# A change to a kernel

A Trainium2 kernel in raw Bass. Each change is traced through the code before it is run; then its result is given, and at the end why.

## The inputs

From the reference program:

~~~python
D_MODEL = 1024
BATCH = 1
SEQ = 512
DEPTH = 1
DEC_BATCH = 8
DEC_SEQ = 8
PAST_LEN = 1024
PAGE_SIZE = 128
HEAD_DIM = 64
ATTN_HEADS = 8
DILATED_GROUPS = ((128, 1), (512, 4), (2048, 16))
N_GROUPS = 3
ATTN_WIDTH = ATTN_HEADS * HEAD_DIM
RWKV_HEADS = 8
RWKV_WIDTH = RWKV_HEADS * HEAD_DIM
DECAY_LORA = 64
ICLR_LORA = 64
GATE_LORA = 128
D_FF = 2816
Q_BLOCK = 128
RMS_EPS = 1e-6
LN_X_EPS = 64e-5
ATTN_COLS = N_GROUPS * 3 * ATTN_WIDTH
SHIFT_SPLITS = (RWKV_WIDTH, 2 * RWKV_WIDTH, 3 * RWKV_WIDTH, 3 * RWKV_WIDTH + DECAY_LORA, 3 * RWKV_WIDTH + DECAY_LORA + ICLR_LORA)
SHIFT_COLS = 3 * RWKV_WIDTH + DECAY_LORA + ICLR_LORA + GATE_LORA
GATE_COLS = 2 * D_MODEL
IN_COLS = ATTN_COLS + SHIFT_COLS + GATE_COLS
kernel_name = 'hybrid_dilated_rwkv7_decoder_step'
~~~

The reference program's inputs, by name, type and shape:

~~~text
x_prompt: float32 [1, 512, 1024]
x_sample: float32 [8, 8, 1024]
cache_kv_w128: float32 [1, 8, 128, 2, 8, 64]
cache_kv_w512: float32 [1, 8, 512, 2, 8, 64]
cache_kv_w2048: float32 [1, 8, 1024, 2, 8, 64]
state_wkv: float32 [1, 8, 8, 64, 64]
state_shift: float32 [1, 8, 1792]
ffn1_norm: float32 [1, 1024]
ffn1_w_gate: float32 [1, 1024, 2816]
ffn1_w_up: float32 [1, 1024, 2816]
ffn1_w_down: float32 [1, 2816, 1024]
mix_norm: float32 [1, 1024]
w_in: float32 [1, 1024, 8448]
attn_q_norm: float32 [1, 3, 64]
attn_k_norm: float32 [1, 3, 64]
rwkv_mu: float32 [1, 1792]
rwkv_w0: float32 [1, 512]
rwkv_w_lora_up: float32 [1, 64, 512]
rwkv_a0: float32 [1, 512]
rwkv_a_lora_up: float32 [1, 64, 512]
rwkv_g_lora_up: float32 [1, 128, 512]
rwkv_k_k: float32 [1, 512]
rwkv_k_a: float32 [1, 512]
rwkv_r_k: float32 [1, 8, 64]
rwkv_ln_gain: float32 [1, 512]
rwkv_ln_bias: float32 [1, 512]
w_branch_attn: float32 [1, 512, 1024]
w_branch_rwkv: float32 [1, 512, 1024]
w_out: float32 [1, 1024, 1024]
ffn2_norm: float32 [1, 1024]
ffn2_w_gate: float32 [1, 1024, 2816]
ffn2_w_up: float32 [1, 1024, 2816]
ffn2_w_down: float32 [1, 2816, 1024]
~~~

## The kernel

This version passes the check below. Parts that the changes do not touch are left out, as marked.

~~~python
from contextlib import ExitStack
import numpy as np
import concourse.bass as bass
from concourse import mybir
F32 = mybir.dt.float32
F32R = mybir.dt.float32r
ALU = mybir.AluOpType
ACT = mybir.ActivationFunctionType
AX = mybir.AxisListType
D, FF = 1024, 2816
SEQ, DB, DS = 512, 8, 8
NS = DB * DS
# ... lines 13 to 18 left out
DH = 64
# ... lines 20 to 23 left out
C0 = float(np.exp(-0.5))
CH = 64
NCH = SEQ // CH
# ... lines 27 to 34 left out
_n = 0
for _name, _w in (("g1", 8), ("gm", 8), ("g2", 8), ("mu", 14), ("w0", 4), ("a0", 4), ("kk", 4), ("ka", 4), ("rk", 4),
                  ("lng", 4), ("lnb", 4), ("qg", 3), ("kg", 3), ("slp", 8), ("sls", 4), ("eps", 3), ("lnc", 4)):
    COLS[_name] = _n
    _n += _w
# ... lines 40 to 47 stand in the diff
NCONST = _n
CFIRST = 3 * 128
XL = KD // 2
PIECE = (15, 18, 16)
N_PIECE = 8 + 28 + 64
QKV_ORDER = ((0, 0), (0, 1), (1, 2), (2, 2), (1, 0), (1, 1), (2, 0), (2, 1), (0, 2))
WARM = 3
FILL = {"norm": 5, "tokens": (10, 1, 0, 0), "bonus": 0, "level": (1, 1, 1, 1, 0), "mv": 2, "xk": 2, "chunk": (1, 1, 1, 1, 1, 1, 1, 1)}
LEVELS = ("m4", "m8", "m16", "m32", "m64")
NMASK = 512 + NKEY
def constants():
    c = np.zeros((128, NCONST), np.float32)
# ... lines 60 to 65 stand in the diff
    put("ones", np.ones((128, 128)))
# ... lines 67 to 77 stand in the diff
    put("IU8", (t // DS == s // DS) & (t <= s))
    put("seq", (np.arange(64)[:, None] // DS == np.arange(8)[None, :]))
    reset = np.ones(NT)
    reset[0:SEQ:CH] = 0
    reset[SEQ::DS] = 0
    put("reset", np.broadcast_to(reset, (128, NT)))
    m = np.zeros((128, NMASK), np.float32)
    def negdist(dist, ok):
        return np.where(ok, -dist, NEG)
    res, sub = np.arange(128)[:, None] // 32, np.arange(128)[:, None] % 32
    key = np.arange(32)[None, :]
# ... lines 89 to 93 left out
    key = np.arange(128)[None, :]
# ... lines 95 to 97 left out
    row = np.arange(128)
    b, tt = (row // 16)[:, None], (row % 8)[:, None]
    o = 512
    for g in range(3):
# ... lines 102 to 104 left out
        kb, kt = (np.arange(64) // 8)[None, :], (np.arange(64) % 8)[None, :]
# ... lines 106 to 108 left out
def sample_positions(g):
    p = np.arange(PASTS[g])
# ... lines 111 to 113 left out
        self.eng, self.sem, self.base, self.k = eng, sem, 0, 0
# ... lines 115 to 129 left out
def build(nc, t):
    ctx = ExitStack()
    sems = {}
    def sem(name):
        if name not in sems:
            sems[name] = ctx.enter_context(nc.semaphore(name))
        return sems[name]
    def sb(c, name, shape, dt=F32):
        return c.enter_context(nc.sbuf_tensor(name, shape, dt))
    with ctx:
# ... lines 140 to 145 left out
        ps = ctx.enter_context(nc.psum_tensor("ps", [128, 8, 512], F32))
# ... lines 147 to 149 left out
        def K(name, rows=128):
            o, w = KCOL[name]
            return con[0:rows, o:o + w]
# ... lines 153 to 167 left out
        with ExitStack() as c:
            LR, LM, ZZ, XX, XT = ([sb(c, "%s%d" % (n, h), [128, 512]) for h in range(2)]
# ... lines 170 to 175 left out
            FM = sb(c, "fm", [128, 5, NT])
            KA, BH, KH, RH, UV = (FM[:, i] for i in range(5))
            TOK = sb(c, "tok", [128, 4, 4, 128])
            MV, W1 = sb(c, "mv", [128, 4, 128]), sb(c, "w1", [128, 4, 128])
            XK, UU = sb(c, "xk", [128, 512]), sb(c, "uu", [128, 4, 128])
            ST, XTK, GG = sb(c, "st", [128, NCH + 1, DH]), sb(c, "xtk", [128, 4, 128]), sb(c, "gg", [128, 2, 4, 128])
# ... lines 182 to 209 left out
        SLR, SLM, SZZ, SXX, SXT, SNK, SMK, SNB, SMV, SW1 = (a[0:64, :] for a in (
            LR[0], LM[0], ZZ[0], XX[0], XT[0], LM[1], ZZ[1], LR[1], XX[1], XT[1]))
        SUU = flat(W1)[0:64]
        TOS = [a[0:64, 0:512] for a in (CC, CX, EM, EP)]
        SPREAD = [[a[0:64, 0:512] for a in p] for p in ((UR, UK), (PR[0], PR[1]))]
        SXK, SU0 = XK[:, 0:256], SW[:, 0:256]
        SST = TOK[:, :, :, :].rearrange("p a t n -> p a (t n)")
# ... lines 217 to 227 left out
        def split_hi(act, P, par_, words):
# ... lines 229 to 231 left out
            nc.scalar.activation(w_hi[par_][:, 0:words], w_raw[par_][:, 0:words], ACT.Copy).then_inc(hi_done, 1)
# ... lines 233 to 248 left out
        def three_pass(par_, a_hi, a_lo, k0, nk, b, ready=None):
            for k in range(nk):
                if ready is not None and k >= ready[2]:
# ... lines 252 to 257 left out
        def keep_warm(bank, n):
            for _ in range(n):
                nc.tensor.matmul(ps[0:64, bank, 0:128], K("ident")[:, 0:64], K("ones"), start=True, stop=True)
# ... lines 261 to 290 left out
                last = nc.tensor.matmul(ps[:, 4 + c, 0:HC], K("ones"), SQ[m][q][:, c * HC:(c + 1) * HC], start=start, stop=stop)
            last.then_inc(sem("sq_summed"), 1)
        def units_and_squares(pe, m, P0, one):
# ... lines 294 to 296 left out
            with pe.Fori(1, 4) as j:
# ... lines 298 to 302 left out
        def splits_and_squares(act, m, P0, words):
# ... lines 304 to 309 left out
            with act.Fori(1, 3) as j:
# ... lines 311 to 321 left out
        def norm_act(act, own, m):
# ... lines 323 to 327 left out
            for k in range(KD):
                act.wait_ge(sem("hf_ready"), 8 * m + k + 1)
                nc.scalar.activation(h_hi[:, k, :], hf[k % 2][:, :], ACT.Copy).then_inc(sem("h_hi_ready"), 1)
# ... lines 331 to 350 left out
        def ffn_pe(pe, f, P0):
            def up(half, j0):
                with pe.Fori(j0, HALF) as j:
                    P = P0 + 15 * half + j
                    unit(pe, P, 0)
                    unit(pe, P, 1)
            def down(half):
                first = P0 + 15 * half + HALF
                done = HALF * (2 * f + half)
# ... lines 360 to 363 left out
                if (f, half) == (0, 1):
                    units_and_squares(pe, 1, first, one)
                else:
                    with pe.Fori(0, 4) as j:
# ... lines 368 to 375 left out
        def ffn_act(act, f, P0):
            def pair(P, j, words):
# ... lines 378 to 383 left out
                nc.scalar.activation(g_hi[:, j, :], gt[:, :], ACT.Copy).then_inc(sem("g_hi_ready"), 1)
                act.drain()
            def up(half):
                with act.Fori(0, HALF - 1) as j:
                    pair(P0 + 15 * half + j, j, W8)
                pair(P0 + 15 * half + HALF - 1, HALF - 1, W11)
            def down(half):
                first = P0 + 15 * half + HALF
                with act.Fori(1, 4) as j:
# ... lines 393 to 401 left out
            else:
                with act.Fori(0, 2) as half:
                    up(half)
                    down(half)
        def ffn_dve(dve, f, P0):
            with dve.Fori(0, 2) as half:
                with dve.Fori(0, HALF) as j:
                    P, G = P0 + 15 * half + j, HALF * (2 * f + half) + j
# ... lines 410 to 418 left out
                with dve.Fori(0, 4) as j:
                    P = P0 + 15 * half + HALF + j
                    for q in range(2):
                        dve.wait_ge(unit_done, 2 * P + q + 1)
                        dve.wait_ge(evac[q], P)
                        nc.vector.scalar_tensor_tensor(two(x[:, 2 * j + q, :]), bank2(2 * q), 0.5, two(x[:, 2 * j + q, :]),
                                                       ALU.mult, ALU.add).then_inc(evac[q], 1)
                        dve.drain()
        def ffn_pool(pool, P0):
            with pool.Fori(0, 2) as half:
                with pool.Fori(0, HALF) as j:
                    for q in range(2):
                        split_lo(pool, P0 + 15 * half + j, q, W8)
                with pool.Fori(0, 4) as j:
                    for q in range(2):
                        split_lo(pool, P0 + 15 * half + HALF + j, q, W11)
# ... lines 435 to 438 left out
        def ffn_sp(sp, P0, w8_0, w11_0):
            def some(half, j0, j1, down):
                def one(j):
                    for q in range(2):
                        if down:
                            load_unit(sp, P0 + 15 * half + HALF + j, q, t["w11"][w11_0 + 8 * half + 2 * j + q], W11)
                        else:
                            load_unit(sp, P0 + 15 * half + j, q, t["w8"][w8_0 + 22 * half + 2 * j + q], W8)
                    if down:
                        copy_cache(sp, 0 if P0 == 0 else 1, 4 * half + j)
                    else:
                        copy_cache(sp, 2, (-1 if P0 == 0 else 21) + 11 * half + j)
                with sp.Fori(j0, j1) as j:
# ... lines 452 to 459 left out
            else:
                with sp.Fori(0, 2) as half:
                    some(half, 0, HALF, False)
                    some(half, 0, 4, True)
# ... lines 464 to 473 left out
        def rows_of(h):
            return slice(64 * h, 64 * h + 64)
        def tile_of(a, T, h):
            return a[64 * h:64 * h + 64, T * 128:(T + 1) * 128]
        def rwkv_pe(pe):
# ... lines 479 to 485 stand in the diff
                        unit(pe, P, q)
                    filled = 0
                    def fill(slices):
                        nonlocal filled
                        for _ in range(slices):
                            P, q = gate_units((cc, c2))[filled // KD]
# ... lines 492 to 498 left out
                    pe.wait_ge(sem("lora_w%d" % c2), 16 * (cc + 1))
# ... lines 500 to 508 left out
                    for c in range(2):
                        last = nc.tensor.matmul(ps[:, 6 + c, 0:HC], K("bones"), TT[:, c * HC:(c + 1) * HC], start=True, stop=True)
                    last.then_inc(sem("kk_norm"), 1)
                    for a, arr, need in ((0, KA, 1), (1, BH, 2), (2, KH, 3), (3, UV, 4)):
# ... lines 513 to 516 left out
                        for T in range(4):
                            last = nc.tensor.transpose(ps[:, 4 + a, T * 128:(T + 1) * 128], arr[:, T * 128:(T + 1) * 128], K("ident"))
# ... lines 519 to 522 left out
                    for c in range(2):
                        last = nc.tensor.matmul(ps[:, 4 + c, 0:HC], K("bones"), TT[:, c * HC:(c + 1) * HC], start=True, stop=True)
# ... lines 525 to 538 left out
                    def read(n, h):
                        kind, a, d = counts[n]
                        if kind == "A":
                            pe.wait_ge(sem("mat_a%d" % h), N_A * ct + a)
                        else:
# ... lines 544 to 560 stand in the diff
                        for h in range(2):
                            bank_free(n, h)
                            if lv == 0:
                                pe.wait_ge(sem("inv_init%d" % h), ct + 1)
                            else:
                                read(n - 1, h)
                                pe.wait_ge(sem("lm_ready%d" % h), 4 * ct + lv)
                            product(n, h, cols(LM[h]), cols(XT[h]))
                        if lv < 4:
                            for h in range(2):
                                read(n, h)
                                bank_free(n + 1, h)
                                product(n + 1, h, cols(ZZ[h]), cols(XX[h]))
                            for h in range(2):
                                bank_free(n + 2, h)
                                product(n + 2, h, cols(XX[h]), cols(ZZ[h]))
                            n += 3
                        else:
                            for h in range(2):
                                read(n, h)
                                bank_free(n + 1, h)
                                product(n + 1, h, cols(XX[h]), cols(ZZ[h]))
                            n += 2
# ... lines 584 to 616 stand in the diff
                    for T in range(4):
                        for e in range(2):
                            tok = slice(64 * e, 64 * e + 64)
# ... lines 620 to 628 stand in the diff
                            for h in range(2):
                                o = ps[rows_of(h), IN_BANK[e], 64 * T:64 * T + 64]
                                nc.tensor.matmul(o, TOK[rows, 2, T, rows_of(h)], TOK[rows, 3, T, rows_of(h)], start=(T == 0),
                                                 stop=False, skip_group_check=True)
                                last = nc.tensor.matmul(o, TOK[rows, 1, T, rows_of(h)], W1[rows, T, rows_of(h)], start=False, stop=False,
# ... lines 634 to 637 left out
                    for ch in range(1, NCH):
                        e, T = ch % 2, ch // 2
                        pe.wait_ge(sem("st_ready"), 1 + NCH * ct + ch)
                        nc.tensor.matmul(ps[:, IN_BANK[e], 64 * T:64 * T + 64], GG[:, e, T, :], ST[:, ch, :], start=False, stop=True,
                                         skip_group_check=True).then_inc(sem("ds_done"), 1)
                        if ch == 1:
                            for h in range(2):
                                rows = rows_of(h)
                                for k in range(4):
                                    nc.tensor.matmul(ps[rows, 5, k * 128:(k + 1) * 128], TOK[:, 3, k, rows],
                                                     LM[h][:, k * 128:(k + 1) * 128], start=(k == 0), stop=False, skip_group_check=True)
                        for h in range(2):
# ... lines 650 to 662 stand in the diff
                        pe.wait_ge(sem("u_ready"), 2 * ct + h + 1)
                        for T in range(4):
                            last = nc.tensor.matmul(ps[rows, 5, T * 128:(T + 1) * 128], UU[:, T, rows], LR[h][:, T * 128:(T + 1) * 128],
                                                    start=False, stop=True, skip_group_check=True)
                    last.then_inc(sem("o_done"), 1)
        def rwkv_act(act, own):
            def take(P, q, n, e, tile):
# ... lines 670 to 672 left out
                nc.scalar.activation(two(PR[q][:, :]), bank2(2 * q), ACT.Copy).then_inc(evac[q], 1)
                act.drain()
                act.wait_ge(evac[q], P + 1)
                nc.scalar.activation(SH[:, tile, :], PR[q][:, SEQ - 1:NT:DS], ACT.Copy).then_inc(sem("shift_kept"), 1)
# ... lines 677 to 686 left out
            with act.Fori(0, 2) as cc:
                own.enter(cc, 2 * 4)
                for c2 in range(2):
                    ct = 2 * cc + c2
                    for P, q, n in rw_units((cc, c2)):
                        take(P, q, n, 2 + 6 * cc + 3 * c2 + n, 4 * n + ct)
                    def gate_out(n):
                        P, q = gate_units((cc, c2))[n]
# ... lines 695 to 697 left out
                        nc.scalar.activation(two(GS[q][:, :]), bank2(2 * q), ACT.Copy).then_inc(evac[q], 1)
# ... lines 699 to 707 left out
                    nc.scalar.activation(TT[:, :], KA, ACT.Square).then_inc(sem("kk_sq"), 1)
# ... lines 709 to 718 left out
                    for a in range(2):
                        act.wait_ge(sem("tr_done"), 4 * ct + a + 1)
                        nc.scalar.activation(TOK[:, a].rearrange("p t n -> p (t n)"), ps[:, 4 + a, :], ACT.Copy).then_inc(sem("tok_a"), 1)
                        act.drain()
                    gate_out(1)
                    act.wait_ge(sem("fm_ready"), 4 * ct + 4)
                    nc.scalar.activation(SV[:, ct], FM[:, :, SEQ:NT], ACT.Copy)
                    own(nc.scalar.activation(SVP[:, ct], EP[:, SEQ + DS - 1:NT:DS], ACT.Copy))
# ... lines 727 to 739 stand in the diff
                    act.drain()
                    act.wait_ge(sem("xtk_done"), ct + 1)
                    nc.scalar.activation(XTK[:, :, :].rearrange("p t n -> p (t n)"), ps[:, 5, :], ACT.Copy).then_inc(sem("xtk_evac"), 1)
                    act.drain()
# ... lines 744 to 749 stand in the diff
                    act.wait_ge(sem("o_done"), ct + 1)
                    nc.scalar.activation(o_rw[:, ct, 0:SEQ], ps[:, 5, :], ACT.Copy).then_inc(sem("o_evac"), 1)
                    act.drain()
                    gate_out(3)
# ... lines 754 to 759 left out
        def rwkv_dve(dve, own):
# ... lines 761 to 763 left out
            V.memset(ST[:, 0, :], 0.0).then_inc(sem("st_ready"), 1)
            dve.drain()
            dve.wait_ge(sem("rw_loaded"), 32)
            def mix(P, q, out, mu, tile):
# ... lines 768 to 774 left out
                V.scalar_tensor_tensor(out, out, mu, p[:, :], ALU.mult, ALU.add).then_inc(sem("mixed"), 1)
# ... lines 776 to 778 left out
            with dve.Fori(0, 2) as cc:
                own.enter(cc, RW_OWN)
                for c2 in range(2):
                    ct = 2 * cc + c2
                    for (P, q, n), out in zip(rw_units((cc, c2)), (UR[:, :], UK[:, :], UV)):
                        mix(P, q, out, P1("mu", 4 * n + ct), 4 * n + ct)
                    dve.wait_ge(sem("mixed"), 2 + 3 * (ct + 1))
                    V.tensor_scalar(KA, UK[:, :], P1("kk", ct), None, ALU.mult).then_inc(sem("kkr_ready"), 1)
                    dve.drain()
                    dve.wait_ge(sem("gates_ready"), ct + 1)
                    own(V.tensor_tensor_scan(CC[:, :], K("reset"), SW[:, :], 0.0, ALU.mult, ALU.add))
                    V.tensor_tensor(CX[:, :], CC[:, :], SW[:, :], ALU.subtract).then_inc(sem("cum_ready"), 1)
                    dve.drain()
                    own(V.tensor_scalar(BH, AA[:, :], 1.0, P1("ka", ct), ALU.subtract, ALU.mult))
                    own(V.scalar_tensor_tensor(UK[:, :], BH, 1.0, UK[:, :], ALU.add, ALU.mult))
                    rsqrt_dve(own, dve, RS_CT + ct + 1, bank2(6), SW[:, :], TT[:, :], 1)
                    own(V.scalar_tensor_tensor(TT[:, :], KA, back(1), SW[:, :], ALU.mult, ALU.mult))
                    dve.wait_ge(sem("exps_ready"), ct + 1)
                    V.tensor_tensor(KA, TT[:, :], CX[:, :], ALU.mult).then_inc(sem("fm_ready"), 1)
                    dve.drain()
                    own(V.tensor_tensor(TT[:, :], TT[:, :], AA[:, :], ALU.mult))
                    V.scalar_tensor_tensor(BH, TT[:, :], -1.0, EM[:, :], ALU.mult, ALU.mult).then_inc(sem("fm_ready"), 1)
                    dve.drain()
                    V.tensor_tensor(KH, UK[:, :], EM[:, :], ALU.mult).then_inc(sem("fm_ready"), 1)
# ... lines 803 to 807 left out
                    for a in range(2, 4):
                        dve.wait_ge(sem("tr_done"), 4 * ct + a + 1)
                        V.tensor_copy(TOK[:, a].rearrange("p t n -> p (t n)"), ps[:, 4 + a, :]).then_inc(sem("tok_d"), 1)
                        dve.drain()
                    dve.wait_ge(sem("bonus_sum"), ct + 1)
# ... lines 813 to 821 stand in the diff
                        dve.drain()
                        n_d[h] += 1
                    def my(h):
                        dve.wait_ge(sem("mat_d%d" % h), N_D * ct + n_d[h])
                    dve.wait_ge(sem("x_kept"), 16)
                    for h in range(2):
                        dve.wait_ge(sem("mat_done%d" % h), NPROD * ct + 2)
# ... lines 829 to 837 stand in the diff
                    for lv in range(5):
                        n = 2 + 3 * lv
                        if lv < 4:
                            for h in range(2):
                                dve.wait_ge(sem("mat_done%d" % h), NPROD * ct + n + 1)
                                V.tensor_tensor(by_tile(LM[h][:, :]), by_tile(LR[h][:, :]), mask(LEVELS[lv + 1]), ALU.mult)\
                                    .then_inc(sem("lm_ready%d" % h), 1)
                                dve.drain()
                            for h in range(2):
                                dve.wait_ge(sem("mat_done%d" % h), NPROD * ct + n + 3)
                                if lv == 0:
# ... lines 849 to 869 stand in the diff
                        ins = V.tensor_tensor(GG[rows, :, :, rows], ps[rows, 5:7, :].rearrange("p e (t n) -> p e t n", n=128)[:, :, :, rows],
                                              K("id2")[rows].unsqueeze(1).unsqueeze(1).to_broadcast([64, 2, 4, DH]), ALU.add)
                    ins.then_inc(sem("gg_evac"), 1)
                    dve.drain()
                    dve.wait_ge(sem("inflow_done"), ct + 1)
                    for ch in range(NCH):
                        e, T = ch % 2, ch // 2
                        if ch:
                            dve.wait_ge(sem("ds_done"), (NCH - 1) * ct + ch)
                        V.tensor_scalar(ST[:, ch + 1, :], ps[:, IN_BANK[e], 64 * T:64 * T + 64], EP[:, 64 * ch + 63:64 * ch + 64], None,
# ... lines 880 to 882 left out
                    for h in range(2):
                        dve.wait_ge(sem("u_done"), 2 * ct + h + 1)
                        V.tensor_tensor(UU[:, :, rows_of(h)], ps[:, 6 + h, 0:256].rearrange("p (t n) -> p t n", n=DH),
                                        W1[:, :, rows_of(h)], ALU.add).then_inc(sem("u_ready"), 1)
# ... lines 887 to 894 left out
        def rwsam_pe(pe):
            def heads(bank, lhs, rhs, where=mc):
                for ct, h in HEADS:
                    last = nc.tensor.matmul(ps[0:64, bank, where(ct, h)], lhs(ct, h), rhs(ct, h), start=True, stop=True)
                last.then_inc(sem("smat"), 1)
            def scores(bank, a, b):
                for ct, h in HEADS:
                    last = nc.tensor.matmul(ps[0:64, bank + h, 64 * ct:64 * ct + 64], SV[rows_of(h), ct, a, :], SV[rows_of(h), ct, b, :],
# ... lines 903 to 908 left out
            for i, a in enumerate((0, 1, 2, 4)):
                for ct in range(CT):
                    last = nc.tensor.transpose(ps[0:64, 4 + i, 128 * ct:128 * ct + 128], SV[:, ct, a, :], K("ident"))
# ... lines 912 to 931 left out
            for ct, h in HEADS:
                last = nc.tensor.matmul(ps[rows_of(h), 5, 64 * ct:64 * ct + 64], TOS[0][:, hc(ct, h)], SXT[:, mc(ct, h)],
# ... lines 934 to 939 left out
            for ct, h in HEADS:
                for b in range(DB):
                    c = slice(64 * ct + 8 * b, 64 * ct + 8 * b + 8)
                    last = nc.tensor.matmul(ps[rows_of(h), 6, c], SST[rows_of(h), ct, 64 * b:64 * b + 64], SXK[rows_of(h), c],
# ... lines 944 to 946 left out
            for ct in range(CT):
                last = nc.tensor.transpose(ps[0:64, 7, 128 * ct:128 * ct + 128], SU0[:, 64 * ct:64 * ct + 64], K("ident"))
            last.then_inc(sem("smat"), 1)
            pe.wait_ge(sem("s_dve"), 6)
            for h in range(2):
                for ct in range(CT):
                    o = ps[rows_of(h), 4, 64 * ct:64 * ct + 64]
                    nc.tensor.matmul(o, SUU[:, hc(ct, h)], SNB[:, mc(ct, h)], start=(ct == 0), stop=False, skip_group_check=True)
                    nc.tensor.matmul(o, TOS[3][:, hc(ct, h)], SNK[:, mc(ct, h)], start=False, stop=True, skip_group_check=True)
                    for b in range(DB):
                        c = slice(64 * ct + 8 * b, 64 * ct + 8 * b + 8)
                        last = nc.tensor.matmul(ps[rows_of(h), 0, c], SST[rows_of(h), ct, 64 * b:64 * b + 64],
                                                SV[rows_of(h), ct, 3, 8 * b:8 * b + 8], start=True, stop=True)
            last.then_inc(sem("smat"), 1)
            for ct, h in HEADS:
# ... lines 962 to 964 left out
                o = ps[rows_of(h), 5 + ct % 2, :]
                nc.tensor.matmul(o, TOS[1][:, hc(ct, h)], SPREAD[h][0], start=True, stop=False)
                nc.tensor.matmul(o, TOS[2][:, hc(ct, h)], SPREAD[h][1], start=False, stop=True).then_inc(sem("s_dstate"), 1)
        def rwsam_act(act, own):
            def take(need, out, src):
                act.wait_ge(sem("smat"), need)
                nc.scalar.activation(out, src, ACT.Copy).then_inc(sem("s_act"), 1)
                act.drain()
            nc.scalar.preload_act_table_set("natural_log_exp_and_others")
            for i in range(2):
                act.wait_ge(sem("s_tr"), i + 1)
                nc.scalar.activation(TOS[i], ps[0:64, 4 + i, :], ACT.Copy).then_inc(sem("s_tok_a"), 1)
# ... lines 977 to 984 left out
            nc.scalar.activation(o_rw[:, :, SEQ:NT], ps[:, 4, 0:256].rearrange("p (c n) -> p c n", c=CT), ACT.Copy)\
# ... lines 986 to 990 left out
        def rwsam_dve(dve, own):
# ... lines 992 to 994 left out
            def mask(name):
                return K(name, 64)[:, 0:64].unsqueeze(1).to_broadcast([64, 8, 64])
# ... lines 997 to 1000 left out
            def mask4(name):
                return K(name, 64)[:, 0:64].unsqueeze(1).unsqueeze(1).to_broadcast([64, 2, CT, 64])
# ... lines 1003 to 1007 left out
            own(V.tensor_tensor(by_pair(SXT), score_banks(2), mask4("m2T"), ALU.mult))
            dve.wait_ge(sem("s_act"), 1)
            own(V.tensor_tensor(by_head(SXX), by_head(SLR), mask("m2"), ALU.mult))
            V.tensor_tensor(by_head(SXX), by_head(SXX), mask("ident"), ALU.add)
            V.tensor_tensor(by_head(SXT), by_head(SXT), mask("ident"), ALU.add)
            V.tensor_tensor(by_head(SLM), by_head(SLR), mask("m4"), ALU.mult).then_inc(sem("s_inv"), 1)
# ... lines 1014 to 1016 left out
            V.tensor_tensor(SXX, SXX, ps[0:64, 7, :], ALU.add)
            V.tensor_tensor(SXT, SXT, ps[0:64, 4, :], ALU.add)
            V.tensor_tensor(by_head(SLM), by_head(SLR), mask("m8"), ALU.mult).then_inc(sem("s_inv"), 1)
# ... lines 1020 to 1022 left out
            V.tensor_tensor(SXT, SXT, ps[0:64, 7, :], ALU.add).then_inc(sem("s_dve"), 1)
            dve.drain()
            for i, (out, m) in enumerate(((SMK, "SU8"), (SNB, "IU8"), (SNK, "IU8"))):
# ... lines 1026 to 1033 left out
            V.tensor_tensor(SUU, SW1, ps[0:64, 7, :], ALU.add).then_inc(sem("s_dve"), 1)
# ... lines 1035 to 1039 left out
            V.tensor_tensor(o_rw[:, :, SEQ:NT], o_rw[:, :, SEQ:NT], ps[:, 0, 0:256].rearrange("p (c n) -> p c n", c=CT), ALU.add)\
                .then_inc(sem("o_sample"), 1)
            dve.drain()
            seq = K("seq", 64).unsqueeze(2).to_broadcast([64, 8, 64])
            for ct in range(CT):
                for h in range(2):
                    if ct:
                        dve.wait_ge(sem("s_dstate"), 2 * ct + h - 1)
                    for a, src in ((0, SUU), (1, TOS[3])):
                        ins = V.tensor_tensor(by_head(SPREAD[h][a]), src[:, hc(ct, h)].unsqueeze(1).to_broadcast([64, 8, 64]),
# ... lines 1050 to 1055 left out
        def new_state(dve, own, ct):
# ... lines 1057 to 1060 left out
            V.tensor_tensor(s3, s3, SVP[:, ct, :].unsqueeze(2).to_broadcast([128, DB, DH]), ALU.mult).then_inc(sem("s_new"), 1)
# ... lines 1062 to 1071 left out
                    last = nc.tensor.matmul(ps[:, 4 + c, 0:HC], K("bones"), o_rw[:, ct, c * HC:(c + 1) * HC], start=True, stop=True)
# ... lines 1073 to 1078 left out
                    last = nc.tensor.matmul(ps[:, 6 + c, 0:HC], K("bones"), FS[ct % 2][:, c * HC:(c + 1) * HC], start=True, stop=True)
# ... lines 1080 to 1162 left out
                                last = nc.tensor.matmul(ps[:, 4 + c, 0:HC], K("bones"), asq[:, c * HC:(c + 1) * HC],
                                                        start=True, stop=True)
# ... lines 1165 to 1177 left out
                                nc.tensor.transpose(ps[:, 6, 128 * T:128 * T + 128], QKV[:, 0, 2, 128 * T:128 * T + 128], K("ident"))
                            for j in range(3):
                                last = nc.tensor.transpose(ps[0:64, 7, 128 * j:128 * j + 128], QKV[:, j, 2, SEQ:NT], K("ident"))
# ... lines 1181 to 1238 left out
                                last = nc.tensor.transpose(ps[:, TBANK[h], 128 * i:128 * i + 128], a, K("ident"))
# ... lines 1240 to 1275 left out
                            last = nc.tensor.transpose(ps[0:w, TBANK[tl % 2], 128 * i:128 * i + 128], SB[:, c:c + w], K("ident"))
# ... lines 1277 to 1280 left out
                        last = nc.tensor.transpose(ps[:, OUT_T, 128 * n:128 * n + 128], ON[:, n, :], K("ident"))
# ... lines 1282 to 1302 left out
                        last = nc.tensor.transpose(ps[:, SOUT_T, 128 * e:128 * e + 128], OS[:, 128 * e:128 * e + 128], K("ident"))
                    last.then_inc(sem("os_tr"), 1)
        def att_act(act):
            own = Drained(act)
            nc.scalar.preload_act_table_set("natural_log_exp_and_others")
            with act.Fori(0, 2) as cc:
                for c2 in range(2):
# ... lines 1310 to 1314 left out
                    for P, q, n in at_units(cc, c2):
# ... lines 1316 to 1321 left out
                        nc.scalar.activation(two(QKV[:, g, kind, :]), bank2(2 * q), ACT.Copy).then_inc(evac[q], 1)
# ... lines 1323 to 1327 left out
                    act.wait_ge(evac[us_last(cc, c2)[1]], us_last(cc, c2)[0] + 1)
# ... lines 1329 to 1340 left out
                    for n in range(4):
# ... lines 1342 to 1347 left out
                        nc.scalar.activation(PT[0][:, 0:m, :].rearrange("p k n -> p (k n)"), ps[:, TBANK[0], 0:128 * m],
                                             ACT.Copy).then_inc(sem("pt_copied0"), 1)
# ... lines 1350 to 1492 left out
        def merge_act(act):
            for k in range(8):
                src = o_at[:, k, :] if k < 4 else o_rw[:, k - 4, :]
                nc.scalar.activation(o_hi[:, k, :], src, ACT.Copy).then_inc(sem("o_hi_ready"), 1)
                act.drain()
            with act.Fori(0, 4) as jj:
                for q in range(2):
# ... lines 1500 to 1506 left out
                    nc.scalar.activation(m_hi[:, j, :], mA[:, :], ACT.Copy).then_inc(sem("m_hi_ready"), 1)
                    act.drain()
            splits_and_squares(act, 2, P_OUT, W8)
        def merge_dve(dve, own):
# ... lines 1511 to 1516 left out
            with dve.Fori(0, 4) as jj:
                own.enter(jj, 2)
                for q in range(2):
# ... lines 1520 to 1527 left out
                    V.tensor_tensor(mA[:, :], mA[:, :], sR[:, :], ALU.add).then_inc(sem("mrg_ready"), 1)
# ... lines 1529 to 1535 left out
            with dve.Fori(0, 4) as jj:
                for q in range(2):
                    P = P_OUT + jj
                    dve.wait_ge(unit_done, 2 * P + q + 1)
                    V.tensor_tensor(two(x[:, 2 * jj + q, :]), two(x[:, 2 * jj + q, :]), bank2(2 * q), ALU.add).then_inc(evac[q], 1)
# ... lines 1541 to 1628 left out
        def _(sp):
# ... lines 1630 to 1641 left out
            with sp.Fori(0, 2) as cc:
                sp.wait_ge(sem("lora_done"), 1 + 4 * cc)
                for c2 in range(2):
                    sp.dma_start(LO[c2][:, :], t["lora"][2 * cc + c2]).then_inc(sem("lora_w%d" % c2), 16)
# ... lines 1646 to 1697 left out
def kernel(**inputs):
# ... lines 1699 to 1712 left out
    for ct in range(CT):
# ... lines 1714 to 1722 left out
    def cols(v, n):
        return v.reshape(n, 128).T
# ... lines 1725 to 1770 left out
~~~

## The check

Each version is built for the chip and then run in the instruction-level simulator with its race detector on. The run must end, and the outputs must be finite and agree with the reference within bounds. A version can fail by a data race, a semaphore race, a deadlock, NaN or inf, wrong values, a read of memory that it has not written, or a refusal by the build. The simulator fills memory that was never written with NaN and refuses most reads of bytes that still belong to an earlier tile.

## Change 1, to the kernel above

~~~diff
--- before.py
+++ after.py
@@ -40,8 +40,8 @@
 NPAR = _n
 KCOL = {}
 _n = 0
-for _name, _w in (("ident", 128), ("ones", 128), ("bones", 128), ("m2T", 128), ("m2", 128), ("m4", 128), ("m8", 128),
-                  ("m16", 128), ("m32", 128), ("m64", 128), ("SU", 128), ("IU", 128), ("SU8", 64), ("IU8", 64),
+for _name, _w in (("ident", 128), ("ones", 128), ("bones", 128), ("m2T", 64), ("m2", 64), ("m4", 64), ("m8", 64),
+                  ("m16", 64), ("m32", 64), ("m64", 64), ("SU", 64), ("IU", 128), ("SU8", 64), ("IU8", 64),
                   ("seq", 8), ("id2", 64), ("reset", NT)):
     KCOL[_name] = (_n, _w)
     _n += _w
@@ -60,6 +60,8 @@
     def put(name, a):
         o, w = KCOL[name]
         c[:a.shape[0], o:o + w] = a
+    def both(m):
+        return np.concatenate([m[:64, :64], m[64:, 64:]])
     r = np.arange(128)
     t, s = r[:, None], r[None, :]
     put("ident", np.eye(128))
@@ -67,11 +69,11 @@
     put("bones", (t // 64 == s // 64))
     for b in (2, 4, 8, 16, 32, 64):
         m = (t // b == s // b) & (t % b >= b // 2) & (s % b < b // 2)
-        put("m%d" % b, m)
+        put("m%d" % b, both(m))
         if b == 2:
-            put("m2T", m.T)
+            put("m2T", both(m.T))
     put("id2", (t % 64 == s[:, :64]))
-    put("SU", (t // CH == s // CH) & (t < s))
+    put("SU", both((t // CH == s // CH) & (t < s)))
     put("IU", (t // CH == s // CH) & (t <= s))
     t, s = t[:64], s[:, :64]
     put("SU8", (t // DS == s // DS) & (t < s))
@@ -479,7 +481,7 @@
             unit(pe, P_RW, 0, ready=("h_ready", 8, 0))
             unit(pe, P_RW, 1)
             pe.wait_ge(sem("lora_in_ready"), 2)
-            with pe.Fori(0, 2) as cc:
+            for cc in range(2):
                 for c2 in range(2):
                     ct = 2 * cc + c2
                     for P, q, n in rw_units((cc, c2)):
@@ -544,17 +546,25 @@
                             pe.wait_ge(sem("mat_d%d" % h), N_D * ct + d)
                     def product(n, h, lhs, rhs):
                         for T in range(4):
-                            last = nc.tensor.matmul(ps[:, 4 + (2 * n + h) % 4, T * 128:(T + 1) * 128], lhs(T), rhs(T),
-                                                    start=True, stop=True)
+                            for e in range(2):
+                                last = nc.tensor.matmul(ps[rows_of(e), 4 + (2 * n + h) % 4, 64 * T:64 * T + 64], lhs(T, e), rhs(T, e),
+                                                        start=True, stop=True)
                         last.then_inc(sem("mat_done%d" % h), 1)
+                    def whole_product(n, h, lhs, rhs):
+                        for T in range(4):
+                            last = nc.tensor.matmul(ps[:, 4 + (2 * n + h) % 4, T * 128:(T + 1) * 128], tile_of(lhs, T, h),
+                                                    tile_of(rhs, T, h), start=True, stop=True)
+                        last.then_inc(sem("mat_done%d" % h), 1)
+                    def of_chunk(a, h):
+                        return lambda T, e: a[rows_of(h), 64 * (2 * T + e):64 * (2 * T + e) + 64]
                     def cols(a):
-                        return lambda T: a[:, T * 128:(T + 1) * 128]
+                        return lambda T, e: a[rows_of(e), 64 * T:64 * T + 64]
                     for h in range(2):
                         bank_free(0, h)
-                        product(0, h, lambda T: tile_of(KA, T, h), lambda T: tile_of(BH, T, h))
+                        product(0, h, of_chunk(KA, h), of_chunk(BH, h))
                     for h in range(2):
                         bank_free(1, h)
-                        product(1, h, lambda T: tile_of(BH, T, h), lambda T: tile_of(KA, T, h))
+                        product(1, h, of_chunk(BH, h), of_chunk(KA, h))
                     n = 2
                     for lv in range(5):
                         fill(FILL["level"][lv])
@@ -584,33 +594,34 @@
                     for lhs, rhs in ((KH, KA), (BH, RH), (KH, RH)):
                         for h in range(2):
                             bank_free(n, h)
-                            product(n, h, lambda T: tile_of(lhs, T, h), lambda T: tile_of(rhs, T, h))
+                            if lhs is KH and rhs is KA:
+                                product(n, h, of_chunk(lhs, h), of_chunk(rhs, h))
+                            else:
+                                whole_product(n, h, lhs, rhs)
                         n += 1
                     assert n == NPROD
                     for h in range(2):
                         read(NPROD - 3, h)
                         read(NPROD - 2, h)
                         for T in range(4):
-                            last = nc.tensor.matmul(ps[:, 6, T * 128 + 64 * h:T * 128 + 64 * h + 64], ZZ[h][:, T * 128:(T + 1) * 128],
-                                                    TOK[:, 3, T, 64 * h:64 * h + 64], start=True, stop=True)
+                            for e in range(2):
+                                last = nc.tensor.matmul(ps[rows_of(e), 6, T * 128 + 64 * h:T * 128 + 64 * h + 64],
+                                                        cols(ZZ[h])(T, e), TOK[rows_of(e), 3, T, rows_of(h)], start=True, stop=True)
                     last.then_inc(sem("mv_done"), 1)
                     for h in range(2):
                         read(NPROD - 1, h)
                         for T in range(4):
-                            last = nc.tensor.matmul(ps[64 * h:64 * h + 64, 4, T * 128:(T + 1) * 128], TOK[:, 0, T, 64 * h:64 * h + 64],
-                                                    XT[h][:, T * 128:(T + 1) * 128], start=True, stop=True)
-                    last.then_inc(sem("xk_done"), 1)
-                    for h in range(2):
-                        for T in range(4):
-                            last = nc.tensor.matmul(ps[:, 5, T * 128 + 64 * h:T * 128 + 64 * h + 64], XT[h][:, T * 128:(T + 1) * 128],
-                                                    TOK[:, 0, T, 64 * h:64 * h + 64], start=True, stop=True)
+                            for e in range(2):
+                                last = nc.tensor.matmul(ps[rows_of(e), 5, T * 128 + 64 * h:T * 128 + 64 * h + 64],
+                                                        cols(XT[h])(T, e), TOK[rows_of(e), 0, T, rows_of(h)], start=True, stop=True)
                     last.then_inc(sem("xtk_done"), 1)
                     fill(FILL["mv"])
                     pe.wait_ge(sem("mv_evac"), ct + 1)
                     for h in range(2):
                         for T in range(4):
-                            last = nc.tensor.matmul(ps[:, 7, T * 128 + 64 * h:T * 128 + 64 * h + 64], XT[h][:, T * 128:(T + 1) * 128],
-                                                    MV[:, T, 64 * h:64 * h + 64], start=True, stop=True)
+                            for e in range(2):
+                                last = nc.tensor.matmul(ps[rows_of(e), 7, T * 128 + 64 * h:T * 128 + 64 * h + 64],
+                                                        cols(XT[h])(T, e), MV[rows_of(e), T, rows_of(h)], start=True, stop=True)
                     last.then_inc(sem("w1_done"), 1)
                     fill(FILL["xk"])
                     pe.wait_ge(sem("xtk_evac"), ct + 1)
@@ -620,9 +631,7 @@
                             last = nc.tensor.matmul(ps[:, 5 + e, 128 * T:128 * T + 128], XTK[tok, T, :], TOK[tok, 1, T, :],
                                                     start=True, stop=True)
                     last.then_inc(sem("gg_done"), 1)
-                    pe.wait_ge(sem("xk_evac"), ct + 1)
                     pe.wait_ge(sem("w1_evac"), ct + 1)
-                    nc.tensor.matmul(ps[:, 4, 0:8], K("ident"), W1[:, 0, 0:8], start=True, stop=True)
                     for e in range(2):
                         rows = rows_of(e)
                         for T in range(4):
@@ -650,13 +659,23 @@
                             rows = rows_of(h)
                             nc.tensor.matmul(ps[rows, 5, ch * 64:ch * 64 + 64], ST[rows, ch, :], RH[rows, ch * 64:ch * 64 + 64],
                                              start=False, stop=False, skip_group_check=True)
+                        if ch in (1, 3):
+                            half = ch // 2
+                            if half:
+                                pe.wait_ge(sem("xk_evac"), 2 * ct + 1)
+                            for k in range(4):
+                                for h in range(2):
+                                    last = nc.tensor.matmul(ps[rows_of(h), 6, 64 * k:64 * k + 64], TOK[rows_of(half), 0, k, rows_of(h)],
+                                                            XT[h][rows_of(half), 64 * k:64 * k + 64], start=True, stop=True)
+                            last.then_inc(sem("xk_done"), 1)
                         fill(FILL["chunk"][ch])
                     assert filled == 4 * KD
+                    pe.wait_ge(sem("xk_evac"), 2 * ct + 2)
                     for h in range(2):
                         for ch in range(NCH):
                             e, T = ch % 2, ch // 2
                             last = nc.tensor.matmul(ps[64 * e:64 * e + 64, 6 + h, 64 * T:64 * T + 64],
-                                                    XK[rows_of(h), 64 * ch:64 * ch + 64], ST[rows_of(h), ch, :], start=True, stop=True)
+                                                    XK[rows_of(h), 256 * e + 64 * T:256 * e + 64 * T + 64], ST[rows_of(h), ch, :], start=True, stop=True)
                         last.then_inc(sem("u_done"), 1)
                     for h in range(2):
                         rows = rows_of(h)
@@ -727,13 +746,13 @@
                     act.wait_ge(sem("x_kept"), 16)
                     for h in range(2):
                         act.wait_ge(sem("mat_done%d" % h), NPROD * ct + 1)
-                        nc.scalar.activation(LR[h][:, :], ps[:, 4 + h, :], ACT.Copy).then_inc(sem("mat_a%d" % h), 1)
+                        nc.scalar.activation(LR[h][:, 0:256], ps[:, 4 + h, 0:256], ACT.Copy).then_inc(sem("mat_a%d" % h), 1)
                         act.drain()
                     for lv in range(5):
                         n = 2 + 3 * lv
                         for h in range(2):
                             act.wait_ge(sem("mat_done%d" % h), NPROD * ct + n + 1)
-                            nc.scalar.activation(ZZ[h][:, :], ps[:, 4 + (2 * n + h) % 4, :], ACT.Copy).then_inc(sem("mat_a%d" % h), 1)
+                            nc.scalar.activation(ZZ[h][:, 0:256], ps[:, 4 + (2 * n + h) % 4, 0:256], ACT.Copy).then_inc(sem("mat_a%d" % h), 1)
                             act.drain()
                     act.wait_ge(sem("mv_done"), ct + 1)
                     nc.scalar.activation(MV[:, :, :].rearrange("p t n -> p (t n)"), ps[:, 6, :], ACT.Copy).then_inc(sem("mv_evac"), 1)
@@ -744,6 +763,10 @@
                     act.wait_ge(sem("w1_done"), ct + 1)
                     nc.scalar.activation(W1[:, :, :].rearrange("p t n -> p (t n)"), ps[:, 7, :], ACT.Copy).then_inc(sem("w1_evac"), 1)
                     act.drain()
+                    for half in range(2):
+                        act.wait_ge(sem("xk_done"), 2 * ct + half + 1)
+                        nc.scalar.activation(XK[:, 256 * half:256 * half + 256], ps[:, 6, 0:256], ACT.Copy).then_inc(sem("xk_evac"), 1)
+                        act.drain()
                     gate_out(2)
                     act.wait_ge(sem("st_ready"), 1 + NCH * ct + NCH)
                     act.dma_start(t["wkv_p"][ct], ST[:, NCH, :]).then_inc(sem("wkvp_stored"), 16)
@@ -813,9 +836,9 @@
                     V.tensor_tensor(two(BN[:, ct]), bank2(4), two(UV), ALU.mult).then_inc(sem("bonus_evac"), 1)
                     dve.drain()
                     def by_tile(a):
-                        return a.rearrange("p (t n) -> p t n", t=4)
+                        return a[:, 0:256].rearrange("p (t n) -> p t n", t=4)
                     def mask(name):
-                        return K(name).unsqueeze(1).to_broadcast([128, 4, 128])
+                        return K(name).unsqueeze(1).to_broadcast([128, 4, 64])
                     n_d = [0, 0]
                     def evac_d(h, ins):
                         ins.then_inc(sem("mat_d%d" % h), 1)
@@ -829,9 +852,9 @@
                         evac_d(h, V.tensor_tensor(by_tile(XT[h][:, :]), by_tile(ps[:, 6 + h, :]), mask("m2T"), ALU.mult))
                         dve.wait_ge(sem("mat_a%d" % h), N_A * ct + 1)
                         own(V.tensor_tensor(by_tile(XX[h][:, :]), by_tile(LR[h][:, :]), mask("m2"), ALU.mult))
-                        V.tensor_tensor(by_tile(XX[h][:, :]), by_tile(XX[h][:, :]), mask("ident"), ALU.add)
+                        V.tensor_tensor(by_tile(XX[h][:, :]), by_tile(XX[h][:, :]), mask("id2"), ALU.add)
                         my(h)
-                        V.tensor_tensor(by_tile(XT[h][:, :]), by_tile(XT[h][:, :]), mask("ident"), ALU.add)
+                        V.tensor_tensor(by_tile(XT[h][:, :]), by_tile(XT[h][:, :]), mask("id2"), ALU.add)
                         V.tensor_tensor(by_tile(LM[h][:, :]), by_tile(LR[h][:, :]), mask(LEVELS[0]), ALU.mult)\
                             .then_inc(sem("inv_init%d" % h), 1)
                         dve.drain()
@@ -849,21 +872,23 @@
                                     dve.wait_ge(sem("inv_init%d" % h), ct + 1)
                                 else:
                                     my(h)
-                                evac_d(h, V.tensor_tensor(XX[h][:, :], XX[h][:, :], ps[:, 4 + (2 * n + 2 + h) % 4, :], ALU.add))
-                                evac_d(h, V.tensor_tensor(XT[h][:, :], XT[h][:, :], ps[:, 4 + (2 * n + 4 + h) % 4, :], ALU.add))
+                                evac_d(h, V.tensor_tensor(XX[h][:, 0:256], XX[h][:, 0:256], ps[:, 4 + (2 * n + 2 + h) % 4, 0:256], ALU.add))
+                                evac_d(h, V.tensor_tensor(XT[h][:, 0:256], XT[h][:, 0:256], ps[:, 4 + (2 * n + 4 + h) % 4, 0:256], ALU.add))
                         else:
                             for h in range(2):
                                 dve.wait_ge(sem("mat_done%d" % h), NPROD * ct + n + 2)
                                 my(h)
-                                evac_d(h, V.tensor_tensor(XT[h][:, :], XT[h][:, :], ps[:, 4 + (2 * n + 2 + h) % 4, :], ALU.add))
+                                evac_d(h, V.tensor_tensor(XT[h][:, 0:256], XT[h][:, 0:256], ps[:, 4 + (2 * n + 2 + h) % 4, 0:256], ALU.add))
                     for n, out, m in ((NPROD - 3, ZZ, "SU"), (NPROD - 2, LR, "IU"), (NPROD - 1, LM, "IU")):
                         for h in range(2):
                             dve.wait_ge(sem("mat_done%d" % h), NPROD * ct + n + 1)
-                            evac_d(h, V.tensor_tensor(by_tile(out[h][:, :]), by_tile(ps[:, 4 + (2 * n + h) % 4, :]), mask(m), ALU.mult))
+                            a, b = out[h][:, :], ps[:, 4 + (2 * n + h) % 4, :]
+                            if m == "SU":
+                                evac_d(h, V.tensor_tensor(by_tile(a), by_tile(b), mask(m), ALU.mult))
+                            else:
+                                a, b = (v.rearrange("p (t n) -> p t n", t=4) for v in (a, b))
+                                evac_d(h, V.tensor_tensor(a, b, K(m).unsqueeze(1).to_broadcast([128, 4, 128]), ALU.mult))
                     assert n_d == [N_D, N_D]
-                    dve.wait_ge(sem("xk_done"), ct + 1)
-                    V.tensor_copy(XK[:, :], ps[:, 4, :]).then_inc(sem("xk_evac"), 1)
-                    dve.drain()
                     dve.wait_ge(sem("gg_done"), ct + 1)
                     for h in range(2):
                         rows = rows_of(h)
~~~

### Trace

1. Hunks in order.
- KCOL: m2T, m2 to m64 and SU shrink to 64 columns.
- constants: `both` stacks the two diagonal 64x64 blocks.
- rwkv_pe: the `cc` loop becomes a Python loop.
- product: eight 64x64 matmuls, 256 columns per bank. `whole_product`, `of_chunk` and a new `cols` are added.
- Final product (KH, KA), MV, XTK, W1: per-chunk halves. The bank 4 XK block is removed; XTK stays in bank 5.
- The `xk_evac` wait and the 8-column dummy matmul into bank 4 go.
- Chunk loop: XK is made at ch 1 and ch 3 in bank 6, with `xk_done` and `xk_evac` now counting 2 per ct. The U matmul indexes XK as 256*e+64*T.
- ACT: LR and ZZ copies of 256 columns, and XK copies by half.
- DVE: by_tile and mask of 64 columns, "id2" for "ident", 256-column adds, SU and IU split, XK copy removed.

2. Do masks and shapes agree? by_tile gives [128,4,64], and mask gives K(name) broadcast to [128,4,64] for m2T, m2, LEVELS, id2 and SU, all 64 wide. IU stays 128 and has its own rearrange. id2 is `t % 64 == s[:, :64]`, an identity in each half. The sample code reads `K(name, 64)[:, 0:64]`, which is the top diagonal block, the same values as before. These close.

3. Does the Python `cc` disturb counts? Uses such as `16 * (cc + 1)` and ct = 2*cc+c2 take integers as well, and `unit(pe, P_RW, 0)` already passes a constant. Semaphore values are absolute and the other engines keep their loops. Nothing changes in value.

4. Chunk layout. of_chunk(a,h)(T,e) reads columns 64*(2T+e) on rows of h, and the output is rows of e at 64*T. Chunk 5 has T=2, e=1: rows 64-127, columns 128-191. `cols` reads the same place back. For a level product, the K rows of e and output rows of e hold the same chunk. Within a level product row tile e writes only column half e, so its different row tiles do not meet in one quadrant. TOK[rows_of(e), 3, T, rows_of(h)] holds the tokens of chunk 2T+e. Values agree.

5. XK timing and layout. At ch=1, half=0, so TOK rows 0-63 and XT rows 0-63 give the even chunks into ps[rows_of(h),6,64k]. ACT waits `2 * ct + half + 1` and copies to XK[:,0:256]. At ch=3, PE waits xk_evac 2ct+1, then writes the odd chunks, which go to 256-511. U reads 256*e+64*T after 2ct+2, which matches. ct=0 has waits 1, 2 and ct=3 has 7, 8, equal to the increments. Bank 6 held GG; the DVE gives gg_evac before it writes ST for ch 1, and PE waits st_ready there, so GG has been read. No fault here.

6. Could ACT now block PE? ACT waits for xk_done of ch 3 before gate_out(2). Slices filled before the chunks are 5+11+0+4+2+2=24, so gate units 0 to 2 are complete and unit 3 runs during the chunks. It uses the other pair of banks, freed by gate_out(1), which ACT passes earlier. The exact bank waits in unit() are left out. Nothing printed makes a cycle.

7. The removed dummy matmul: the inflow groups carry `start=(T == 0)` for each e and h, so each bank and row half clears its own bits. XK no longer uses bank 4, so the removed wait protects nothing there.

8. Now the banks around the final products. Level counting: n starts at 2, four levels add 3 (14), the last adds 2 (16), and three products reach NPROD=19. Product n goes to bank 4 + (2n+h)%4. n=16: banks 4, 5. n=17: banks 6, 7. n=18: 36%4=0, so h=0 in bank 4 and h=1 in bank 5.

9. The MV matmuls write bank 6. Bank 6 held n=17, h=0. At h=0, `read(NPROD - 3, 0)` and `read(NPROD - 2, 0)` come first, so bank 6 is drained of product 17 h=0. This closes for both values of h.

10. The XTK matmuls write bank 5. Before the change, the loop with `read(NPROD - 1, h)` wrote bank 4, and the XTK loop followed after both reads. After the change the lines are `for h in range(2): read(NPROD - 1, h)` and then `ps[rows_of(e), 5, T * 128 + 64 * h:...]`. At h=0 PE has waited for mat_d0 at the count of product 18 only, which says that bank 4 is read. Bank 5 holds product 18 of h=1. Who reads it? The DVE, in `for n, out, m in (... (NPROD - 1, LM, "IU"))`, second trip h=1: LM[1] from ps[:,5,:], all 512 columns, then mat_d1.

11. Is there another order between them? PE's last wait on mat_d1 before this point is read(17,1), that is, the evacuation of bank 7. The DVE does (17,0), (17,1), (18,0), (18,1) in sequence. mat_d0 for (18,0) is raised before (18,1) starts. PE is released at that increment and issues eight matmuls into bank 5, columns 0-63, 128-191 and so on, while the DVE begins its read of bank 5. read(18,1) stands only before the h=1 matmuls, too late. The mv_done chain goes to ACT and orders nothing with the DVE. The counts table is left out, but read names only mat_a0 or mat_d0 for h=0.

12. The PSUM page of the Trainium skill says that a TensorE write and a VectorE read in the same bank and quadrant at once collide, and its rule is to semaphore-guard PSUM by bank and quadrant, not by address. Here the same bytes are also involved: the full 128-wide IU read of LM[1] covers the columns overwritten. The release instant makes overlap or the wrong order likely on every schedule, and the missing order exists regardless of timing.

13. Weighing: masks, layout, XK halves and counts agree. The one fault found is the PE write of XTK for h=0 into bank 5, unordered with the DVE read of product 18 for h=1. It is met in the first ct. Wrong LM[1] values would follow only afterwards. The forecast is a data race on PSUM bank 5.

Verdict before the run: it fails with a data race (chance of passing: 5 in 100).

### Result

The version failed with a data race.

~~~text
PsumBankConflict: PSUM bank conflict (core 0): DVE READ(ps) and the earlier PE WRITE(ps) both use PSUM bank 5, partitions 0-31, and nothing orders them: the earlier instruction is PE instruction #3895 and engine DVE is only synchronized with PE instructions through #3872.
Prior Instruction I-1683 :  PE Matmult out=[dt.float32@ps_set+2944:[[4096, 64], [1, 64]]] in=[dt.float32@tok_set+384:[[2048, 64], [1, 64]], dt.float32@xt0_set+192:[[512, 64], [1, 64]]] start_tensor_calc=True stop_tensor_calc=True tile_size=(64, 64) tile_position=(0, 0) 
Current Instruction I-10560 : DVE TensorTensor wait:S[mat_done1]>=R[DVE_tmp_10554] out=[dt.float32@lmask1_set:[[512, 128], [1, 512]]] in=[dt.float32@ps_set+2560:[[4096, 128], [1, 512]], dt.float32@con_set+896:[[1800, 128], [0, 4], [1, 128]]] op=AluOpType.mult  update:S[mat_d1]++1
~~~

## Trying a fix

Steps 10 and 11 found it. The PE write at `ps_set+2944` is XTK with T=3, e=0, h=0 (2560 + 384, `xt0_set+192`); the DVE read at `ps_set+2560` makes LM[1], updating `mat_d1`. Both `read(NPROD - 1, h)` waits must precede the first bank 5 write.

~~~diff
--- before.py
+++ after.py
@@ -611,4 +611,5 @@
                     for h in range(2):
                         read(NPROD - 1, h)
+                    for h in range(2):
                         for T in range(4):
                             for e in range(2):
~~~

PE then waits for the evacuations of product 18 from banks 4 and 5 before any XTK matmul. The DVE needs only products already issued for them, so no cycle arises and no count changes. Bank 6 for MV and bank 7 for W1 are already guarded by product 17's reads. The remaining risk is a second fault in the later XK halves in bank 6, or in left-out waits around gate unit 3; the printed counts there agree. Chance of passing: 85 in 100.

The patched version passed the check.

The pass confirms that PE's XTK writes into bank 5 are now ordered after both evacuations of product 18; it proves neither the left-out waits nor hunks that no run tested alone, and the patched version was not run on a chip. The patch cures the fault. The sentence before the run that both waits must precede the first bank 5 write asks for more than the fault needs: only `read(NPROD - 1, 1)` covers the reader of bank 5, while `read(NPROD - 1, 0)` covers bank 4 and stays where it was. The patch gives up the overlap of the h=0 XTK matmuls with the h=1 evacuation, which was the race itself. The printed lines show no other place to mend.

## Why change 1 failed

The deciding rule is that another engine's access to a PSUM bank and a PE write to the same bank must be ordered by semaphore where they share a 32-partition quadrant, and here the DVE read has to come first because it wants product 18; the Trainium skill's PSUM page gives the guard by bank and quadrant. Before the change the XK loop passed `read(NPROD - 1, h)` for both h while it wrote bank 4, so the separate XTK loop began after both. By that page a chip can collide; if the writes land first, the DVE takes overwritten columns (neither was run on a chip).

The trace in hindsight. The forecast was right, by the real cause. Steps 10 and 11 decided it, on the banks counted in step 8, with 2+12+2+3=19 products. The fill sum of 24 in step 6 and the XK waits 7 and 8 at ct=3 also recount. Step 6 leaned on left-out bank waits and step 11 on the left-out `counts` table; steps 5 and 7 also rest silently on the left-out `IN_BANK`. The patched version's pass showed no fault in the mask layout, the XK halves or the removed dummy matmul.

To carry over. When a block between a set of waits and a later PSUM write is deleted, list every bank that the surviving loop writes in each trip, the first included, and check that the waits already passed by then cover the other engines' last access to that bank in the quadrants written, not only the access for the same index.
